# A change to a kernel

A Trainium2 kernel in Tile. Each change is traced through the code before it is run; then its result is given, and at the end why.

## The inputs

From the reference program:

~~~python
D_MODEL = 1024
BATCH = 1
SEQ = 1024
DEPTH = 1
CHUNK = 64
D_MIX = D_MODEL
N_GROUPS = 4
GW = D_MIX // N_GROUPS
HEAD_DIM = 64
N_HEADS_GROUP = GW // HEAD_DIM
ATTN_LEFT_CHUNKS = 8
N_BAND = ATTN_LEFT_CHUNKS + 1
REL_CLIP = 256
ATTN_SCALE = HEAD_DIM ** -0.5
NEG_INF = -1e30
RWKV_W_RANK = 32
RWKV_A_RANK = 32
RWKV_G_RANK = 64
RWKV_GN_EPS = HEAD_DIM * 1e-5
LRU_CONV = 4
LRU_C = 8.0
LRU_BLOCKS = N_HEADS_GROUP
LRU_BLOCK_DIM = GW // LRU_BLOCKS
ATTN_COLS = 3 * GW
HGRN_COLS = 4 * GW
RWKV_COLS = 3 * GW + RWKV_W_RANK + RWKV_A_RANK + RWKV_G_RANK
LRU_COLS = 2 * GW
D_IN = ATTN_COLS + HGRN_COLS + RWKV_COLS + LRU_COLS
MLP_HIDDEN = 4 * D_MODEL
RMS_EPS = 1e-6
kernel_name = 'hybrid_chunk_causal_block'
~~~

The reference program's inputs, by name, type and shape:

~~~text
x: float32 [1, 1024, 1024]
norm_mix_pre: float32 [1, 1024]
norm_mix_post: float32 [1, 1024]
norm_mlp_pre: float32 [1, 1024]
norm_mlp_post: float32 [1, 1024]
w_in: float32 [1, 1024, 3200]
w_out: float32 [1, 1024, 1024]
attn_rel_bias: float32 [1, 4, 513]
hgrn_lb_logits: float32 [1, 256]
hgrn_norm: float32 [1, 256]
rwkv_mu: float32 [1, 896]
rwkv_w0: float32 [1, 256]
rwkv_w2: float32 [1, 32, 256]
rwkv_a0: float32 [1, 256]
rwkv_a2: float32 [1, 32, 256]
rwkv_g2: float32 [1, 64, 256]
rwkv_k_k: float32 [1, 256]
rwkv_k_a: float32 [1, 256]
rwkv_r_k: float32 [1, 4, 64]
rwkv_ln_w: float32 [1, 256]
rwkv_ln_b: float32 [1, 256]
lru_conv_w: float32 [1, 4, 256]
lru_conv_b: float32 [1, 256]
lru_wa: float32 [1, 4, 64, 64]
lru_ba: float32 [1, 256]
lru_wx: float32 [1, 4, 64, 64]
lru_bx: float32 [1, 256]
lru_lambda: float32 [1, 256]
mlp_w1: float32 [1, 1024, 4096]
mlp_w2: float32 [1, 4096, 1024]
~~~

## The kernel

This version passes the check below. Parts that the changes do not touch are left out, as marked.

~~~python
import math
from contextlib import ExitStack
import concourse.bass as bass
import concourse.tile as tile
from concourse import mybir
from concourse._compat import with_exitstack
F32 = mybir.dt.float32
F32R = mybir.dt.float32r
BF16 = mybir.dt.bfloat16
I32 = mybir.dt.int32
AF = mybir.ActivationFunctionType
ALU = mybir.AluOpType
AX = mybir.AxisListType
MULT, ADD, SUB, MAX, MIN = ALU.mult, ALU.add, ALU.subtract, ALU.max, ALU.min
PSUM = bass.MemoryType.PSUM
DRAM = bass.MemoryType.DRAM
P = 128
D = 1024
SEQ = 1024
# ... lines 20 to 32 stand in the diff
for _name, _w in (("g_pre", 8), ("g_mlp", 8), ("mu", 7), ("w0", 2), ("a0", 2), ("k_k", 2), ("k_a", 2),
                  ("cw", 8), ("cb", 2), ("ba", 2), ("bx", 2), ("lam", 2)):
    VEC[_name] = _n
    _n += _w
NVEC = _n
W_LO, W_K, W_R, W_V = 2560, 2048, 1792, 2304
H_Q, H_F, H_I, H_G = 768, 1024, 1280, 1536
A_Q, A_K, A_V = 0, 256, 512
L_X, L_G = 2688, 2944
# ... lines 42 to 50 left out
def body(ctx: ExitStack, tc: tile.TileContext, A: dict, out: bass.AP, dbg=None, stop_after=None):
    nc = tc.nc
    V, S, G, T = nc.vector, nc.scalar, nc.gpsimd, nc.tensor
    const = ctx.enter_context(tc.tile_pool(name="const", bufs=1))
    dram = ctx.enter_context(tc.tile_pool(name="dram", bufs=1, space=DRAM))
    small = ctx.enter_context(tc.tile_pool(name="small", bufs=2))
    uid = [0]
    def nm(base):
        uid[0] += 1
        return f"{base}_{uid[0]}"
    def bank(name, tag="pa"):
        return psp.tile([P, 512], F32, tag=tag, name=nm(name), bufs=PB[tag])
    def load(name, shape, pool=const):
# ... lines 64 to 71 stand in the diff
    G.memset(bcol[:, 0:1], RMS_EPS)
# ... lines 73 to 78 stand in the diff
        return vecs[:, c:c + 1]
    consts = {}
    def load_consts():
        for name, shape in (("cmask", [P, 512]), ("masks", [P, 2 * P]), ("bones", [P, 2]), ("rkw", [P, 4]),
                            ("lo2", [P, 256]), ("lnw", [P, 256]), ("lnb", [P, 256]), ("hnorm", [P, 256]),
                            ("lgate", [P, 512])):
            consts[name] = load(name, shape, keep)
        lm = ub("lm")[:, 0:6 * CH]
        nc.sync.dma_start(lm, A["lmask"])
        lm8 = keep.tile([P, 6 * CH], mybir.dt.uint8, tag="lm8", name="lm8")
        V.tensor_copy(lm8[:], lm)
        consts["lmask"] = lm8
# ... lines 91 to 123 stand in the diff
        return mx.tile([P, 512], dt, tag="uc", name=nm(name), bufs=NC)
    def ud(name, dt=F32):
        return mx.tile([P, 512], dt, tag="ud", name=nm(name), bufs=ND)
    def ud3(name, w, dt=F32):
        return mx.tile([P, 512 // w, w], dt, tag="ud", name=nm(name), bufs=ND)
    def ub3(name, w, dt=F32):
# ... lines 130 to 135 stand in the diff
    hlast = [keep.tile([P, 1], F32, name=f"hlast{j}") for j in range(2)]
    kk = [keep.tile([P, SEQ], F32, name=f"kk{j}") for j in range(2)]
    vv = keep.tile([P, NK, 256], F32, name="vv")
    sp8 = keep.tile([P, 4], F32, name="sp8")
    zqs = [keep.tile([P, 4, 2, CH], F32, name=f"zq{i}") for i in range(2)]
    rs1 = keep.tile([P, 4], F32, name="rs1")
    hS = [keep.tile([P, CH], F32, name=f"hS{j}") for j in range(2)]
    wsrc = {}
    off = 0
    for c, w in win_groups():
        wsrc[c] = [A["win"][off + i] for i in range(w // P)]
        off += w // P
    x1d = dram.tile([SEQ, D], F32, name="x1d")
    mixd = [dram.tile([NK, P, TH], F32, name=f"mixd{i}") for i in range(2)]
    def norm_split(hf, xs, rb):
        hs = []
# ... lines 152 to 154 left out
            hi = hp.tile([P, TH], F32R, tag="hh", name=nm("hh"))
            lo = hp.tile([P, TH], F32R, tag="hl", name=nm("hl"), bufs=10)
# ... lines 157 to 160 left out
        h = hp.tile([P, TH], F32, tag="hl", name=nm("xT"), bufs=10)
        nc.sync.dma_start(h[:], A["xT"][:, k, hf * TH:(hf + 1) * TH])
        return h
    def inv_rms(pss, rs):
        S.activation(rs[:], pss, AF.Sqrt, bias=B_EPS, scale=1.0 / D)
        V.reciprocal(rs[:], rs[:])
    def spread(rs):
        rb = bank("rb", "fm")
        for t in range(4):
            dg = small.tile([P, P], F32, tag="pdg", name=nm("pdg"))
            V.tensor_scalar(dg[:], ident[:], rs[:, t:t + 1], None, MULT)
# ... lines 172 to 191 stand in the diff
        ss = small.tile([P, 4], F32, tag="prs", name=nm("prs"))
        for t in range(4):
            xt = wpool[0].tile([P, 1024], F32, tag="wr", name=nm("xsq"), bufs=2)
            nc.sync.dma_start(xt[:], A["x"][TH + t * P:TH + (t + 1) * P, :])
            S.activation(xt[:], xt[:], AF.Square, accum_out=ss[:, t:t + 1])
        inv_rms(ss[:], rs1)
    def prep1():
        xs = {k: xload(1, k) for k in range(2)}
        def get(k):
            h = xs[k]
            if k > 0 and k + 1 < NK:
                xs[k + 1] = xload(1, k + 1)
# ... lines 204 to 210 stand in the diff
            ks = slice(k * P, (k + 1) * P)
            T.matmul(ps[:], wh[:, ks], hi[:], start=(k == 0), stop=False)
            T.matmul(ps[:], wh[:, ks], lo[:], start=False, stop=False)
            T.matmul(ps[:], wl[:, ks], hi[:], start=False, stop=(k == NK - 1))
        return ps
    def proj_tm(hs, col):
        pss = [bank("tm", "fm") for _ in range(2)]
        for i, src in enumerate(wsrc[col]):
# ... lines 219 to 237 left out
        om = consts["om"]
        tmp = u("shtmp")
        S.activation(tmp[:], ps[:], AF.Identity, scale=om[:, j:j + 1])
        xs = u(name)
# ... lines 242 to 249 left out
        om = consts["om"]
# ... lines 251 to 257 left out
        al, be, kt, rt, vt = [], [], [], [], []
# ... lines 259 to 385 left out
        p1 = bank("p1")
# ... lines 387 to 391 left out
        T1 = u3("T1", 32)
# ... lines 393 to 395 left out
        p2 = bank("p2")
# ... lines 397 to 405 left out
        st = small.tile([P, 16, 6], F32, tag="st", name=nm("st"), bufs=1)
# ... lines 407 to 518 left out
    def to_mix(y, hf, f0, tile2k, ptag):
        for j in range(2):
            pm = bank("pm", ptag)
            for t in range(4):
                T.transpose(pm[:, t * P:(t + 1) * P], y[t // 2][:, t % 2, j * P:(j + 1) * P], ident[:])
            m = tile2k("mx")
            S.copy(m[:], pm[:])
            nc.sync.dma_start(mixd[hf][f0 + j], m[:])
# ... lines 527 to 547 stand in the diff
        for j in range(2):
            pq = proj_fm(hs, H_Q + j * P)
            q2 = ub("q2")
            S.activation(q2[:], pq[:], AF.Tanh, scale=0.5)
            V.scalar_tensor_tensor(q2[:], q2[:], 1.0, pq[:], ADD, MULT)
# ... lines 553 to 555 left out
        pi = proj_tm(hs, H_I)
# ... lines 557 to 559 left out
        pg = proj_tm(hs, H_G)
# ... lines 561 to 566 left out
        for j in range(2):
            key, cum, q2 = fq[j]
            G.tensor_tensor(gg[j][:], gg[j][:],
                            consts["hnorm"][:, j * P:(j + 1) * P].unsqueeze(1).to_broadcast([P, 4, P]), MULT)
            att = [ub3("att", P) for _ in range(2)]
# ... lines 572 to 589 stand in the diff
                for p in range(2):
                    r = slice(64 * p, 64 * p + 64)
                    up = lambda t: t[r].rearrange("p (t b two h) -> p t b two h", t=4, two=2, h=h)[:, :, :, 1, :]
                    V.tensor_tensor(zq[r, :, p, :].rearrange("p t (b h) -> p t b h", h=h), up(z), up(q2), MULT)
                pz = bank("pz", "ph")
                for t in range(4):
                    T.matmul(pz[:, t * P:(t + 1) * P], z[:, t * P:(t + 1) * P], zq[:, t, :, :].rearrange("p a b -> p (a b)"), start=True, stop=True)
                for p in range(2):
                    V.copy_predicated(att[p][:].rearrange("p t (b two h) -> p t b two h", two=2, h=h)[:, :, :, 1, :],
                                      lmask[:, li * CH:(li + 1) * CH].rearrange("p (b h) -> p b h", h=h).unsqueeze(1)
# ... lines 600 to 606 stand in the diff
            dots = small.tile([P, 4, 2], F32, tag="dots", name=nm("dots"))
            S.copy(dots[:], pdt[:, 0:8].rearrange("p (t h) -> p t h", h=2))
            qe = ub("qe")
            S.activation(qe[:], cum[:], AF.Exp)
            lamz = small.tile([P, 8], F32, tag="lamz", name=nm("lamz"))
            qe3, c38 = c3(qe[:]), c3(cum[:])
            S.copy(lamz[:], qe3[:, :, CH - 1])
            V.tensor_tensor(qe[:], qe[:], q2[:], MULT)
# ... lines 615 to 621 stand in the diff
            ket = ub3("ket", P)
            S.copy(ket[:], pke[:].rearrange("p (t f) -> p t f", f=P))
            sall = ub3("sall", CH)
            for cc in range(2):
                pin = bank("pin", "ph")
# ... lines 627 to 688 left out
            bias = mx.tile([P, 640], F32, tag="bias", name=nm("bias"), bufs=1)
# ... lines 690 to 711 left out
                pt = mx.tile([P, 5, P], F32, tag="pt", name=nm("pt"), bufs=2)
# ... lines 713 to 730 left out
    def lru_setup():
# ... lines 732 to 739 left out
        V.memset(w[2][:], 1.0 / 17)
        for n in (15, 13, 11, 9, 7, 5, 3, 1):
            V.tensor_tensor(w[2][:], w[2][:], w[1][:], MULT)
# ... lines 743 to 758 stand in the diff
                if hf:
# ... lines 760 to 824 stand in the diff
                        hi, lo = mhl[k]
                        tsl = slice(t * P, (t + 1) * P)
                        cs = slice(c * 512, (c + 1) * 512)
                        T.matmul(pss[t][:], hi[:, tsl], wh[:, cs], start=(k == 0), stop=False)
                        T.matmul(pss[t][:], hi[:, tsl], wl[:, cs], start=False, stop=False)
# ... lines 830 to 1008 stand in the diff
            load_consts()
            lru_setup()
# ... lines 1011 to 1028 stand in the diff
    f = {k: np.asarray(v) for k, v in inputs.items()}
    a = {}
    x = f["x"][0]
    a["x"] = x
    a["xT"] = x.T.reshape(NK, P, SEQ).transpose(1, 0, 2)
# ... lines 1034 to 1036 left out
        per = 1024 // w
# ... lines 1038 to 1042 left out
    cw = f["lru_conv_w"][0]
# ... lines 1044 to 1079 left out
    a["lgate"] = g.reshape(P, 512)
    rel = np.clip(np.arange(640)[None, :] - 512 - np.arange(P)[:, None], -256, 256) + 256
    ab = f["attn_rel_bias"][0][:, rel]
    ab[:, :CH, 576:] = -1e30
    ab[:, CH:, :CH] = -1e30
# ... lines 1085 to 1091 stand in the diff
    import concourse.bacc as bacc
    from concourse.bass_utils import run_bass_kernel_spmd
    a = pack(inputs)
# ... lines 1095 to 1102 left out
~~~

## The check

Each version is built for the chip and then run in the instruction-level simulator with its race detector on. The run must end, and the outputs must be finite and agree with the reference within bounds. A version can fail by a data race, a semaphore race, a deadlock, NaN or inf, wrong values, a read of memory that it has not written, or a refusal by the build. The simulator fills memory that was never written with NaN and refuses most reads of bytes that still belong to an earlier tile. Tile gives a tile its slot at its first write; tiles of one tag take their slots in the order in which the code first writes them, while other ready work may be reordered; a deadlock over slots is found when the kernel is built.

## Change 1, to the kernel above

~~~diff
--- before.py
+++ after.py
@@ -20,13 +20,19 @@
 TH = 512
 NK = 8
 NHID = 32
-NA, NB, NC, ND = 18, 13, 7, 5
+NA, NB, NC, ND = 18, 11, 5, 5
 PB = {"fm": 2, "pa": 2, "py": 1, "pb": 2, "ph": 1}
 CH = 64
 RMS_EPS = 1e-6
 GN_EPS = 64 * 1e-5
+GELU_C = math.sqrt(2.0 / math.pi)
 DECAY_C = math.exp(-0.5)
-ORDER = ("ALH", "HAL")
+PRIO_UP = 400
+NFILL = 4
+NWR, NHL, NHO, NS1, NHL2, NY = 4, 6, 2, 4, 4, 4
+GROUPS = (1, 3, 4, 4, 4)
+ORDER = ("RALH", "RHAL")
+PRIO = {"p1": 700, "R0": 0, "A0": 0, "L0": 0, "H0": 0, "R1": 200, "A1": 0, "L1": 200, "H1": 0}
 LEVELS = (32, 16, 8, 4, 2, 1)
 VEC = {}
 _n = 0
@@ -64,8 +70,8 @@
         t = pool.tile(shape, F32, tag=name, name=name)
         nc.sync.dma_start(t[:], A[name])
         return t
-    vecs = load("vecs", [P, NVEC])
-    ident = load("ident", [P, P])
+    vecs = const.tile([P, NVEC], F32, tag="vecs", name="vecs")
+    ident = const.tile([P, P], F32, tag="ident", name="ident")
     ones = const.tile([P, P], F32, tag="ones", name="ones")
     G.memset(ones[:], 1.0)
     bcol = const.tile([P, 4], F32, tag="bcol", name="bcol")
@@ -73,6 +79,8 @@
     G.memset(bcol[:, 1:2], -math.log(2.0))
     G.memset(bcol[:, 2:3], 4.0 * RMS_EPS)
     G.memset(bcol[:, 3:4], GN_EPS)
+    warm = const.tile([P, 1], F32, tag="warm", name="warm")
+    S.activation(warm[:], bcol[:, 0:1], AF.Sqrt)
     B_EPS, B_LN, B_4EPS, B_GN = (bcol[:, i:i + 1] for i in range(4))
     def vec(name, i=0):
         c = VEC[name] + i
@@ -91,33 +99,35 @@
         om = keep.tile([P, 25], F32, tag="om", name="om")
         V.tensor_scalar(om[:, 0:7], vecs[:, VEC["mu"]:VEC["mu"] + 7], -1.0, 1.0, MULT, ADD)
         V.tensor_scalar(om[:, 9:11], vecs[:, VEC["k_k"]:VEC["k_k"] + 2], -1.0, None, MULT)
-        V.tensor_scalar(om[:, 11:13], vecs[:, VEC["ba"]:VEC["ba"] + 2], -1.0, None, MULT)
         for i, name in ((13, "bx"), (15, "k_k"), (17, "k_a"), (21, "w0"), (23, "a0")):
             V.tensor_scalar(om[:, i:i + 2], vecs[:, VEC[name]:VEC[name] + 2], 0.5, None, MULT)
         V.tensor_scalar(om[:, 19:21], om[:, 17:19], -1.0, 1.0, MULT, ADD)
         consts["om"] = om
-    def wload(src):
+    def wload(src, eng=None):
         wp = wpool[0]
         raw = wp.tile([P, 1024], F32, tag="wr", name=nm("wr"), bufs=2)
         nc.sync.dma_start(raw[:], src)
         hi = wp.tile([P, 1024], F32R, tag="wh", name=nm("wh"))
         S.copy(hi[:], raw[:])
         lo = wp.tile([P, 1024], F32R, tag="wl", name=nm("wl"))
-        G.tensor_tensor(lo[:], raw[:], hi[:].bitcast(F32), SUB)
+        (eng or G).tensor_tensor(lo[:], raw[:], hi[:].bitcast(F32), SUB)
         return hi, lo
     def split(eng_lo, hi, lo, src, scale=None):
         S.copy(hi, src)
         eng_lo.tensor_tensor(lo, src, hi.bitcast(F32), SUB)
     part1 = ctx.enter_context(ExitStack())
     wpool = [part1.enter_context(tc.tile_pool(name="wp", bufs=2))]
-    psp = part1.enter_context(tc.tile_pool(name="psp", bufs=1, space=PSUM))
+    psp_ = ctx.enter_context(ExitStack())
+    psp = psp_.enter_context(tc.tile_pool(name="psp", bufs=1, space=PSUM))
     hp = part1.enter_context(tc.tile_pool(name="hp", bufs=8))
-    keep = part1.enter_context(tc.tile_pool(name="keep", bufs=1))
-    mx = part1.enter_context(tc.tile_pool(name="mx", bufs=2))
+    ma = part1.enter_context(tc.tile_pool(name="ma", bufs=2))
+    right = ctx.enter_context(ExitStack())
+    keep = right.enter_context(tc.tile_pool(name="keep", bufs=1, side="right"))
+    mx = right.enter_context(tc.tile_pool(name="mx", bufs=2, side="right"))
     def u(name, dt=F32):
-        return mx.tile([P, 512], dt, tag="ua", name=nm(name), bufs=NA)
+        return ma.tile([P, 512], dt, tag="ua", name=nm(name), bufs=NA)
     def u3(name, w, dt=F32):
-        return mx.tile([P, 512 // w, w], dt, tag="ua", name=nm(name), bufs=NA)
+        return ma.tile([P, 512 // w, w], dt, tag="ua", name=nm(name), bufs=NA)
     def ub(name, dt=F32):
         return mx.tile([P, 512], dt, tag="ub", name=nm(name), bufs=NB)
     def uc(name, dt=F32):
@@ -130,6 +140,7 @@
         return mx.tile([P, 512 // w, w], dt, tag="ub", name=nm(name), bufs=NB)
     def w4(name, shape):
         return mx.tile(shape, F32, tag="w4", name=nm(name), bufs=2)
+    early = {}
     lastc = keep.tile([P, 7], F32, name="lastc")
     cum_dummy = None
     x3c = [keep.tile([P, 3], F32, name=f"x3c{j}") for j in range(2)]
@@ -172,20 +183,24 @@
             T.matmul(rb[:, t * P:(t + 1) * P], ones[:], dg[:], start=True, stop=True)
         return rb
     def prep0():
-        xs = []
-        sq = [u("sqa") for _ in range(2)]
+        xs, sqs = [], []
         for k in range(NK):
             h = xload(0, k)
             xs.append(h)
-            if k == 0:
-                S.activation(sq[0][:], h[:], AF.Square)
-            else:
-                S.activation(sq[1][:], h[:], AF.Square)
-                V.tensor_tensor(sq[0][:], sq[0][:], sq[1][:], ADD)
+            sq = u("sqa")
+            S.activation(sq[:], h[:], AF.Square)
+            sqs.append(sq)
+            if k == 3:
+                nc.sync.dma_start(vecs[:], A["vecs"])
+                nc.sync.dma_start(ident[:], A["ident"])
+            if k:
+                V.tensor_tensor(sqs[0][:], sqs[0][:], sq[:], ADD)
+        for c in (W_LO, W_K):
+            early[c] = wload(wsrc[c][0])
         pss = bank("pst", "fm")
         rs = small.tile([P, 4], F32, tag="prs", name=nm("prs"))
         for t in range(4):
-            T.matmul(pss[:, t:t + 1], sq[0][:, t * P:(t + 1) * P], ones[:, 0:1], start=True, stop=True)
+            T.matmul(pss[:, t:t + 1], sqs[0][:, t * P:(t + 1) * P], ones[:, 0:1], start=True, stop=True)
         inv_rms(pss[:, 0:4], rs)
         return norm_split(0, lambda k: xs[k], spread(rs))
     def stats1():
@@ -204,7 +219,7 @@
             return h
         return norm_split(1, get, spread(rs1))
     def proj_fm(hs, col):
-        wh, wl = wload(wsrc[col][0])
+        wh, wl = early.pop(col) if col in early else wload(wsrc[col][0])
         ps = bank("fm", "fm")
         for k in range(NK):
             hi, lo = hs[k]
@@ -527,21 +542,19 @@
     def hgrn(hf, hs):
         lmask = consts["lmask"][:]
         fq, pfs = [], []
+        kp = mx.tile([P, 2, 512], F32, tag="kp", name=nm("kp"), bufs=1)
         for j in range(2):
             pf = proj_fm(hs, H_F + j * P)
-            ab = ub("fabs")
-            S.activation(ab[:], pf[:], AF.Abs)
-            S.activation(ab[:], ab[:], AF.Exp, scale=-1.0)
-            pfs.append((pf, ab))
-        for pf, ab in pfs:
-            S.activation(ab[:], ab[:], AF.Ln, bias=1.0)
+            S.activation(kp[:, j, :], pf[:], AF.Abs)
+            S.activation(kp[:, j, :], kp[:, j, :], AF.Exp, scale=-1.0)
+            pfs.append(pf)
+        S.activation(kp[:], kp[:], AF.Ln, bias=1.0)
         for j in range(2):
-            pf, ab = pfs[j]
+            pf, key = pfs[j], kp[:, j, :]
             lf = ub("lf")
-            V.scalar_tensor_tensor(lf[:], pf[:], 0.0, ab[:], MIN, SUB)
-            key = ab
-            V.tensor_tensor(key[:], lf[:], pf[:], SUB)
-            S.activation(key[:], key[:], AF.Exp, bias=B_LN)
+            V.scalar_tensor_tensor(lf[:], pf[:], 0.0, key, MIN, SUB)
+            V.tensor_tensor(key, lf[:], pf[:], SUB)
+            S.activation(key, key, AF.Exp, bias=B_LN)
             cum = ub("cum")
             V.tensor_tensor_scan(cum[:], consts["cmask"][:], lf[:], 0.0, MULT, ADD)
             fq.append((key, cum))
@@ -572,18 +585,18 @@
             for p in range(2):
                 G.memset(att[p][:], 0.0)
             for li, h in enumerate(LEVELS):
-                v4 = lambda t: t[:].rearrange("p (b two h) -> p b two h", two=2, h=h)
+                v4 = lambda t: t.rearrange("p (b two h) -> p b two h", two=2, h=h)
                 z = ub("z")
-                z4 = v4(z)
+                z4 = v4(z[:])
                 if h > 1:
-                    c4 = v4(cum)
+                    c4 = v4(cum[:])
                     ref = c4[:, :, 0, h - 1:h].to_broadcast([P, TH // (2 * h), h])
                     G.tensor_tensor(z4[:, :, 1, :], c4[:, :, 1, :], ref, SUB)
                     G.tensor_tensor(z4[:, :, 0, :], ref, c4[:, :, 0, :], SUB)
                     S.activation(z[:], z[:], AF.Exp)
                     V.tensor_tensor(z4[:, :, 0, :], z4[:, :, 0, :], v4(key)[:, :, 0, :], MULT)
                 else:
-                    G.tensor_tensor(z4[:, :, 1, :], v4(cum)[:, :, 1, :], v4(cum)[:, :, 0, :], SUB)
+                    G.tensor_tensor(z4[:, :, 1, :], v4(cum[:])[:, :, 1, :], v4(cum[:])[:, :, 0, :], SUB)
                     S.activation(z4[:, :, 1, :], z4[:, :, 1, :], AF.Exp)
                     G.tensor_copy(z4[:, :, 0, :], v4(key)[:, :, 0, :])
                 zq = zqs[li % 2]
@@ -600,7 +613,7 @@
                                       .to_broadcast([P, 4, CH // h, h]),
                                       pz[:].rearrange("p (t c b h) -> p t c b h", t=4, c=2, h=h)[:, :, p])
             dq = ub("dq")
-            G.tensor_tensor(dq[:], q2[:], key[:], MULT)
+            G.tensor_tensor(dq[:], q2[:], key, MULT)
             pdt = bank("pdt", "ph")
             for t in range(4):
                 T.matmul(pdt[:, 2 * t:2 * t + 2], dq[:, t * P:(t + 1) * P], consts["bones"][:], start=True, stop=True)
@@ -615,7 +628,7 @@
             ke = ub("ke")
             G.tensor_tensor(c3(ke[:]), c38[:, :, CH - 1:CH].to_broadcast([P, 8, CH]), c38, SUB)
             S.activation(ke[:], ke[:], AF.Exp)
-            V.tensor_tensor(ke[:], ke[:], key[:], MULT)
+            V.tensor_tensor(ke[:], ke[:], key, MULT)
             pke = bank("pke", "ph")
             for t in range(4):
                 T.transpose(pke[:, t * P:(t + 1) * P], ke[:, t * P:(t + 1) * P], ident[:])
@@ -743,16 +756,17 @@
             V.tensor_scalar(w[2][:], w[2][:], 1.0 / n, None, ADD)
         V.tensor_tensor(w[2][:], w[2][:], w[0][:], MULT)
         V.tensor_scalar(w[3][:], lam, -1.0, 0.0, MULT, MAX)
-        V.tensor_scalar(w[2][:], w[2][:], 16.0, None, MULT)
-        V.scalar_tensor_tensor(sp8[:, 0:2], w[3][:], 8.0, w[2][:], MULT, ADD)
+        V.tensor_scalar(w[2][:], w[2][:], 8.0, None, MULT)
+        V.scalar_tensor_tensor(sp8[:, 0:2], w[3][:], 4.0, w[2][:], MULT, ADD)
         V.tensor_scalar(sp8[:, 2:4], sp8[:, 0:2], -1.0, None, MULT)
     def lru(hf, hs):
         om = consts["om"]
         st = []
+        cvp = mx.tile([P, 2, TH], F32, tag="cvp", name=nm("cvp"), bufs=1)
         for j in range(2):
             px = proj_fm(hs, L_X + j * P)
-            cv = uc("cv")
-            S.activation(cv[:], px[:], AF.Identity, scale=vec("cw", 6 + j), bias=vec("cb", j))
+            cv = cvp[:, j, :]
+            S.activation(cv, px[:], AF.Identity, scale=vec("cw", 6 + j), bias=vec("cb", j))
             for i in (2, 1, 0):
                 sh = 3 - i
                 V.scalar_tensor_tensor(cv[:, sh:], px[:, 0:TH - sh], vec("cw", 2 * i + j), cv[:, sh:], MULT, ADD)
@@ -760,65 +774,71 @@
                     V.scalar_tensor_tensor(cv[:, 0:sh], x3c[j][:, i:3], vec("cw", 2 * i + j), cv[:, 0:sh], MULT, ADD)
             if hf == 0:
                 V.tensor_copy(x3c[j][:], px[:, TH - 3:TH])
-            gates = []
+            pgs = []
             for i in range(2):
                 pg = bank("plg", "ph")
-                T.matmul(pg[:], consts["lgate"][:, (2 * i + j) * P:(2 * i + j + 1) * P], cv[:], start=True, stop=True)
+                T.matmul(pg[:], consts["lgate"][:, (2 * i + j) * P:(2 * i + j + 1) * P], cv, start=True, stop=True)
                 g = uc("lg")
                 if i == 0:
-                    S.activation(g[:], pg[:], AF.Exp, scale=-1.0, bias=om[:, 11 + j:12 + j])
-                    V.tensor_scalar(g[:], g[:], 1.0, None, ADD)
-                    V.reciprocal(g[:], g[:])
+                    e = uc("le")
+                    V.tensor_scalar(e[:], pg[:], vec("ba", j), 0.0, ADD, MIN)
+                    S.activation(e[:], e[:], AF.Exp)
+                    S.activation(g[:], pg[:], AF.Abs, bias=vec("ba", j))
+                    S.activation(g[:], g[:], AF.Tanh, scale=0.5)
+                    V.scalar_tensor_tensor(g[:], g[:], 1.0, e[:], ADD, MULT)
                 else:
                     S.activation(g[:], pg[:], AF.Tanh, scale=0.5, bias=om[:, 13 + j:14 + j])
-                gates.append(g)
-            gr, gi = gates
+                pgs.append(g)
+            gr, gi = pgs
+            V.scalar_tensor_tensor(gi[:], gi[:], 1.0, cv, ADD, MULT)
             th = uc("lth")
             S.activation(th[:], gr[:], AF.Tanh, scale=sp8[:, j:j + 1])
             a = gr
             S.activation(a[:], gr[:], AF.Exp, scale=sp8[:, 2 + j:3 + j])
-            V.scalar_tensor_tensor(gi[:], gi[:], 1.0, cv[:], ADD, MULT)
-            sq = cv
-            S.activation(sq[:], a[:], AF.Square)
-            V.scalar_tensor_tensor(sq[:], sq[:], 1.0, th[:], ADD, MULT)
-            st.append((a, gi, sq))
-        for a, gi, sq in st:
-            S.activation(sq[:], sq[:], AF.Sqrt, scale=0.25)
+            S.activation(cv, a[:], AF.Square)
+            V.scalar_tensor_tensor(cv, cv, 1.0, th[:], ADD, MULT)
+            st.append((a, gi, cv))
+        S.activation(cvp[:], cvp[:], AF.Sqrt, scale=0.25)
         for j in range(2):
             a, gi, sq = st[j]
-            V.tensor_tensor(gi[:], gi[:], sq[:], MULT)
-            hh = sq
-            V.tensor_tensor_scan(hh[:], a[:], gi[:], 0.0 if hf == 0 else hlast[j][:], MULT, ADD)
+            V.tensor_tensor(gi[:], gi[:], sq, MULT)
+            V.tensor_tensor_scan(sq, a[:], gi[:], 0.0 if hf == 0 else hlast[j][:], MULT, ADD)
             if hf == 0:
-                G.tensor_copy(hlast[j][:], hh[:, TH - 1:TH])
-        pgs = [proj_fm(hs, L_G + j * P) for j in range(2)]
+                G.tensor_copy(hlast[j][:], sq[:, TH - 1:TH])
         for j in range(2):
-            S.activation(st[j][1][:], pgs[j][:], AF.Gelu_apprx_tanh)
-        for j in range(2):
-            ge, hh = st[j][1], st[j][2]
-            V.tensor_tensor(hh[:], hh[:], ge[:], MULT)
+            pg = proj_fm(hs, L_G + j * P)
+            a, w, hh = st[j]
+            S.activation(w[:], pg[:], AF.Square)
+            V.tensor_scalar(w[:], w[:], GELU_C * 0.044715, GELU_C, MULT, ADD)
+            V.tensor_tensor(w[:], w[:], pg[:], MULT)
+            S.activation(w[:], w[:], AF.Tanh)
+            V.scalar_tensor_tensor(w[:], w[:], 1.0, pg[:], ADD, MULT)
+            V.scalar_tensor_tensor(hh, hh, 0.5, w[:], MULT, MULT)
             if dbg:
-                dbg(f"yd{hf}{j}", hh)
-            nc.sync.dma_start(mixd[hf][6 + j], hh[:])
-    def out0():
-        gm = [u("gpost1") for _ in range(2)]
-        for n in range(2):
-            nc.sync.dma_start(gm[n][:], A["gpost"][:, n * 512:(n + 1) * 512])
-        ss = small.tile([P, 4, 2], F32, tag="oss0", name="oss0", bufs=1)
-        rs = small.tile([P, 4], F32, tag="ors0", name="ors0", bufs=1)
+                dbg(f"yd{hf}{j}", cvp[:, j:j + 1, :])
+            nc.sync.dma_start(mixd[hf][6 + j], hh)
+    gm = []
+    def out_load(hf):
         mhl = []
         for k in range(NK):
             m = hp.tile([P, TH], F32, tag="hl", name=nm("mraw"), bufs=10)
-            nc.sync.dma_start(m[:], mixd[0][k])
+            nc.sync.dma_start(m[:], mixd[hf][k])
             hi = hp.tile([P, TH], F32R, tag="hh", name=nm("mh"))
             lo = hp.tile([P, TH], F32R, tag="hl", name=nm("ml"), bufs=10)
             split(V, hi[:], lo[:], m[:])
             mhl.append((hi, lo))
+        return mhl
+    def out_mm(hf, mhl):
+        if hf == 0:
+            for n in range(2):
+                gm.append(u("gpost"))
+                nc.sync.dma_start(gm[n][:], A["gpost"][:, n * 512:(n + 1) * 512])
+        ss = small.tile([P, 4, 2], F32, tag="oss", name=nm("oss"))
         ys = {}
         for n in range(2):
             pss = [bank("po", "fm" if t < 2 else "pa") for t in range(4)]
             for k2 in range(4):
-                wh, wl = wload(A["wout"][n, k2])
+                wh, wl = wload(A["wout"][n, k2], V if hf else G)
                 for t in range(4):
                     for c in range(2):
                         k = 2 * k2 + c
@@ -830,179 +850,301 @@
                         T.matmul(pss[t][:], lo[:, tsl], wh[:, cs], start=False, stop=(k == NK - 1))
             for t in range(4):
                 y = u("yo")
-                V.tensor_copy(y[:], pss[t][:])
-                junk = u("junk")
-                S.activation(junk[:], pss[t][:], AF.Square, accum_out=ss[:, t, n:n + 1])
-                ys[t, n] = y
+                S.activation(y[:], pss[t][:], AF.Square, accum_out=ss[:, t, n:n + 1])
+                if n == 0:
+                    V.tensor_copy(y[:], pss[t][:])
+                ys[t, n] = (y, y if n == 0 else pss[t])
+        return ys, ss
+    def residual(hf, ys, ss):
+        rs = small.tile([P, 4], F32, tag="ors", name=nm("ors"))
+        V.tensor_tensor(rs[:], ss[:, :, 0], ss[:, :, 1], ADD)
+        inv_rms(rs[:], rs)
+        s2 = small.tile([P, 4, 2], F32, tag="oss", name=nm("oss"))
         for t in range(4):
-            V.tensor_tensor(rs[:, t:t + 1], ss[:, t, 0:1], ss[:, t, 1:2], ADD)
-        inv_rms(rs[:], rs)
+            r = slice(hf * TH + t * P, hf * TH + (t + 1) * P)
+            for n in (1, 0):
+                ns = slice(n * 512, (n + 1) * 512)
+                y, src = ys[t, n]
+                xt = u("xres")
+                nc.sync.dma_start(xt[:], A["x"][r, ns])
+                V.scalar_tensor_tensor(y[:], src[:], rs[:, t:t + 1], gm[n][:], MULT, MULT)
+                (V if n else G).tensor_tensor(y[:], y[:], xt[:], ADD)
+                nc.sync.dma_start(x1d[r, ns], y[:])
+                S.activation(xt[:], y[:], AF.Square, accum_out=s2[:, t, n:n + 1])
+        r2 = small.tile([P, 4], F32, tag="mrs", name=nm("mrs"))
+        V.tensor_tensor(r2[:], s2[:, :, 0], s2[:, :, 1], ADD)
+        inv_rms(r2[:], r2)
         for t in range(4):
             for n in range(2):
+                y = ys[t, n][0]
+                if n:
+                    V.tensor_scalar(y[:], y[:], r2[:, t:t + 1], None, MULT)
+                else:
+                    S.mul(y[:], y[:], r2[:, t:t + 1])
+    def part2():
+        right.close()
+        pw1 = ctx.enter_context(tc.tile_pool(name="pw1", bufs=1, side="right", reuse_waits="tile"))
+        ctx2 = ctx.enter_context(ExitStack())
+        pb0 = ctx2.enter_context(tc.tile_pool(name="pb0", bufs=1, side="right", reuse_waits="tile"))
+        raw0_ = ctx2.enter_context(ExitStack())
+        praw0 = raw0_.enter_context(tc.tile_pool(name="praw0", bufs=1, side="right", reuse_waits="tile"))
+        raw0 = [praw0.tile([P, TH], F32, name=f"raw0{k}") for k in range(NK)]
+        B1 = [(pb0.tile([P, TH], F32R, name=f"b1h{k}"), pb0.tile([P, TH], F32R, name=f"b1l{k}")) for k in range(NK)]
+        def raw(name):
+            return pw1.tile([P, 1024], F32, tag="wr", name=nm(name), bufs=NWR)
+        nhl = [0]
+        hl2 = []
+        def hl(name):
+            nhl[0] += 1
+            if hl2 and nhl[0] % (NHL + NHL2) >= NHL:
+                t = hl2[0].tile([P, 2, 512], F32R, tag="hl2", name=nm(name), bufs=NHL2)
+            else:
+                t = pw1.tile([P, 2, 512], F32R, tag="hl", name=nm(name), bufs=NHL)
+            return t
+        def parts(src, name, eng):
+            t = hl(name)
+            S.copy(t[:, 0, :], src)
+            eng.tensor_tensor(t[:, 1, :], src, t[:, 0, :].bitcast(F32), SUB)
+            return t[:, 0, :], t[:, 1, :]
+        hd = [dram.tile([2, P, SEQ], F32, name=f"hd{p}") for p in range(NHID // 2)]
+        def mm1(ps, w, b, start, stop):
+            wh, wl = w
+            for k in range(4):
+                ks = slice(k * P, (k + 1) * P)
+                bh, bl = b[k]
+                T.matmul(ps[:], wh[:, ks], bh[:], start=(start and k == 0), stop=False, skip_group_check=True)
+                T.matmul(ps[:], wh[:, ks], bl[:], start=False, stop=False, skip_group_check=True)
+                T.matmul(ps[:], wl[:, ks], bh[:], start=False, stop=(stop and k == 3), skip_group_check=True)
+        def relu2(dst, src):
+            S.activation(dst, src, AF.Relu)
+            S.activation(dst, dst, AF.Square)
+        def ho(name):
+            return pw1.tile([P, SEQ], F32, tag="ho", name=nm(name), bufs=NHO)
+        def up_first(p):
+            r0 = raw("w1")
+            nc.sync.dma_start(r0[:], A["w1"][2 * p])
+            w = [parts(r0[:, i * 512:(i + 1) * 512], "w11", G) for i in range(2)]
+            a = bankm("pa_")
+            mm1(a, w[0], B1[0:4], True, True)
+            s1 = pw1.tile([P, 512], F32, tag="s1", name=nm("s1"), bufs=NS1)
+            S.copy(s1[:], a[:])
+            return r0, a, s1, w[1]
+        def up_c11(a, w):
+            mm1(a, w, B1[4:8], False, True)
+            h = ho("ho")
+            S.activation(h[:, 0:512], a[:], AF.Relu)
+            V.scalar_tensor_tensor(h[:, 0:512], a[:], 0.0, h[:, 0:512], MAX, MULT)
+            return h
+        def up_rest(p, r0, a, s1, w12, h0, Bt):
+            B22, T1, T2, T3, T4 = Bt
+            r1 = raw("w1")
+            nc.sync.dma_start(r1[:], A["w1"][2 * p + 1])
+            A11, A12, A21, A22 = r0[:, 0:512], r0[:, 512:], r1[:, 0:512], r1[:, 512:]
+            sa = psc.tile([P, 512], F32, tag="sa", name=nm("sa"), bufs=2)
+            G.tensor_tensor(sa[:], A21, A22, ADD)
+            c = bankm("pc_")
+            mm1(c, parts(sa[:], "s1", G), T1, True, True)
+            s5 = psc.tile([P, 512], F32, tag="s5", name=nm("s5"), bufs=2)
+            S.copy(s5[:], c[:])
+            V.tensor_tensor(sa[:], sa[:], A11, SUB)
+            b = bankm("pb_")
+            mm1(b, parts(sa[:], "s2", G), T2, True, True)
+            s6 = psc.tile([P, 512], F32, tag="s6", name=nm("s6"), bufs=2)
+            V.tensor_tensor(s6[:], s1[:], b[:], ADD)
+            V.tensor_tensor(A21, A11, A21, SUB)
+            d = bankm("pd_")
+            mm1(d, parts(A21, "s3", G), T3, True, True)
+            V.tensor_tensor(s5[:], s5[:], d[:], ADD)
+            if h0 is None:
+                h0 = up_c11(a, w12)
+            V.tensor_tensor(A12, A12, sa[:], SUB)
+            mm1(c, parts(A12, "s4", V), B22, False, True)
+            V.tensor_tensor(h0[:, 512:], s6[:], c[:], ADD)
+            relu2(h0[:, 512:], h0[:, 512:])
+            nc.sync.dma_start(hd[p][0], h0[:])
+            mm1(d, parts(A22, "w22", V), T4, False, True)
+            h1 = ho("ho")
+            V.tensor_tensor(h1[:, 0:512], s6[:], d[:], ADD)
+            V.tensor_tensor(h1[:, 512:], s5[:], s6[:], ADD)
+            relu2(h1[:], h1[:])
+            nc.sync.dma_start(hd[p][1], h1[:])
+        y0, ss0 = out_mm(0, out_load(0))
+        m1 = out_load(1)
+        residual(0, y0, ss0)
+        def h2t(ys, k, newbank):
+            ps = newbank("h2")
+            for t in range(4):
+                T.transpose(ps[:, t * P:(t + 1) * P], ys[t, k // 4][0][:, (k % 4) * P:(k % 4 + 1) * P], ident[:])
+            return ps
+        for k in range(NK):
+            ps = h2t(y0, k, lambda n: bank(n, "pb"))
+            S.mul(raw0[k][:], ps[:], vec("g_mlp", k))
+            S.copy(B1[k][0][:], raw0[k][:])
+            V.scalar_tensor_tensor(B1[k][1][:], ps[:], vec("g_mlp", k), B1[k][0][:].bitcast(F32), MULT, SUB)
+        y1, ss1 = out_mm(1, m1)
+        residual(1, y1, ss1)
+        psp_.close()
+        ps2 = ctx.enter_context(tc.tile_pool(name="ps2", bufs=1, space=PSUM, reuse_waits="tile"))
+        def bankm(name):
+            return ps2.tile([P, 512], F32, tag="m", name=nm(name), bufs=8)
+        fst = []
+        def fill(p):
+            r0, a, s1, w12 = up_first(p)
+            fst.append((r0, a, s1, w12, up_c11(a, w12)))
+        with tc.high_priority(offset=PRIO_UP):
+            for p in range(NFILL):
+                fill(p)
+        part1.close()
+        pb1_ = ctx2.enter_context(ExitStack())
+        pb1 = pb1_.enter_context(tc.tile_pool(name="pb1", bufs=1, reuse_waits="tile"))
+        raw1_ = pb1_.enter_context(ExitStack())
+        praw1 = raw1_.enter_context(tc.tile_pool(name="praw1", bufs=1, reuse_waits="tile"))
+        raw1 = [praw1.tile([P, TH], F32, name=f"raw1{k}") for k in range(NK)]
+        Bt = [[(pb1.tile([P, TH], F32R, name=f"bt{i}h{k}"), pb1.tile([P, TH], F32R, name=f"bt{i}l{k}"))
+               for k in range(4)] for i in range(5)]
+        def bsplit(i, k, src, eng):
+            split(eng, Bt[i][k][0][:], Bt[i][k][1][:], src)
+        for k in range(4):
+            g0, g1 = vec("g_mlp", k), vec("g_mlp", k + 4)
+            b12, b22 = raw1[k][:], raw1[k + 4][:]
+            b11, b21 = raw0[k][:], raw0[k + 4][:]
+            pt = h2t(y1, k, bankm)
+            S.mul(b12, pt[:], g0)
+            V.scalar_tensor_tensor(b11, pt[:], g0, b11, MULT, SUB)
+            bsplit(1, k, b11, V)
+            pt = h2t(y1, k + 4, bankm)
+            S.mul(b22, pt[:], g1)
+            V.scalar_tensor_tensor(b11, pt[:], g1, b11, MULT, SUB)
+            bsplit(2, k, b11, G)
+        for k in range(4):
+            b12, b22 = raw1[k][:], raw1[k + 4][:]
+            b11, b21 = raw0[k][:], raw0[k + 4][:]
+            G.tensor_tensor(b12, b22, b12, SUB)
+            bsplit(3, k, b12, V)
+            bsplit(0, k, b22, G)
+            V.tensor_tensor(b11, b21, b11, SUB)
+            bsplit(4, k, b11, V)
+        raw1_.close()
+        raw0_.close()
+        psc = pb1_.enter_context(tc.tile_pool(name="psc", bufs=1, reuse_waits="tile"))
+        for p in range(NHID // 2):
+            if p < NFILL:
+                up_rest(p, *fst[p], Bt)
+            else:
+                r0, a, s1, w12 = up_first(p)
+                up_rest(p, r0, a, s1, w12, None, Bt)
+        ctx2.close()
+        p2 = ctx.enter_context(tc.tile_pool(name="p2", bufs=1, reuse_waits="tile"))
+        hl2.append(p2)
+        acc = [[p2.tile([P, 512], F32, name=f"acc{i}{t}") for t in range(4)] for i in range(7)]
+        nraw = [0]
+        def raw2(name):
+            i = nraw[0] // 4 % (NY + 1)
+            nraw[0] += 1
+            if i == 0:
+                return raw(name)
+            return p2.tile([P, 1024], F32, tag="wr2", name=nm(name), bufs=4 * NY)
+        def tsum(name):
+            return p2.tile([P, 512], F32, tag="ts", name=nm(name), bufs=8)
+        def group(g, ps_, last):
+            ab = []
+            for p in ps_:
+                a0, a1, b0, b1 = (raw2(n) for n in ("ha", "ha", "wb", "wb"))
+                nc.sync.dma_start(a0[:], hd[p][0])
+                nc.sync.dma_start(a1[:], hd[p][1])
+                nc.sync.dma_start(b0[:], A["w2"][2 * p])
+                nc.sync.dma_start(b1[:], A["w2"][2 * p + 1])
+                lo, hi = slice(0, 512), slice(512, 1024)
+                ab.append(dict(A11=a0[:, lo], A21=a0[:, hi], A12=a1[:, lo], A22=a1[:, hi],
+                               B11=b0[:, lo], B12=b0[:, hi], B21=b1[:, lo], B22=b1[:, hi]))
+            def tt(eng, q, o, x, y, op):
+                if o not in q:
+                    q[o] = tsum(o)[:]
+                eng.tensor_tensor(q[o], q[x], q[y], op)
+            order = (0, 1, 4, 5, 2, 6, 3) if last else (0, 4, 5, 6, 1, 2, 3)
+            for i in order:
+                banks = [bankm("q") for _ in range(4)]
+                for n, (p, q) in enumerate(zip(ps_, ab)):
+                    if i == 4:
+                        tt(V, q, "S", "A21", "A22", ADD)
+                        tt(V, q, "T", "B12", "B11", SUB)
+                    elif i == 5:
+                        tt(V, q, "S", "S", "A11", SUB)
+                        tt(V, q, "T", "B22", "T", SUB)
+                    elif i == 6:
+                        tt(V, q, "A21", "A11", "A21", SUB)
+                        tt(V, q, "B12", "B22", "B12", SUB)
+                    elif i == 2:
+                        tt(V, q, "S", "A12", "S", SUB)
+                    elif i == 3:
+                        tt(V, q, "T", "B21", "T", SUB)
+                    x, y = (("A11", "B11"), ("A12", "B21"), ("S", "B22"), ("A22", "T"), ("S", "T"), ("S", "T"),
+                            ("A21", "B12"))[i]
+                    ah, al = parts(q[x], "a2", G)
+                    bh, bl = parts(q[y], "b2", ENGB[i])
+                    for t in range(4):
+                        tsl = slice(t * P, (t + 1) * P)
+                        o = banks[t][:]
+                        T.matmul(o, ah[:, tsl], bh, start=(n == 0), stop=False, skip_group_check=True)
+                        T.matmul(o, ah[:, tsl], bl, start=False, stop=False, skip_group_check=True)
+                        T.matmul(o, al[:, tsl], bh, start=False, stop=(n == len(ps_) - 1), skip_group_check=True)
+                for t in range(4):
+                    if g == 0:
+                        S.copy(acc[i][t][:], banks[t][:])
+                    else:
+                        V.tensor_tensor(acc[i][t][:], acc[i][t][:], banks[t][:], ADD)
+                if last:
+                    finish(i)
+        def add(t, o, x, y):
+            V.tensor_tensor(acc[o][t][:], acc[x][t][:], acc[y][t][:], ADD)
+        gmt = []
+        def finish(i):
+            if i == 0:
+                m = raw("gmlp")
+                nc.sync.dma_start(m[:], A["gmlp"])
+                gmt.append(m)
+            for t in range(4):
+                if i == 1:
+                    add(t, 1, 0, 1)
+                elif i == 4:
+                    pass
+                elif i == 5:
+                    add(t, 5, 5, 0)
+                    add(t, 0, 5, 4)
+                elif i == 2:
+                    add(t, 2, 0, 2)
+                    rows_out(t, acc[1][t], acc[2][t])
+                elif i == 6:
+                    add(t, 4, 6, 0)
+                    add(t, 5, 5, 6)
+                elif i == 3:
+                    add(t, 3, 3, 5)
+                    rows_out(4 + t, acc[3][t], acc[4][t])
+        def rows_out(t, c0, c1):
+            r = slice(t * P, (t + 1) * P)
+            gm = gmt[0]
+            ss = small.tile([P, 4], F32, tag="fss", name=nm("fss"), bufs=4)
+            xt = raw("x1r")
+            nc.sync.dma_start(xt[:], x1d[r, :])
+            for n, c in ((1, c1), (0, c0)):
                 ns = slice(n * 512, (n + 1) * 512)
-                y = ys[t, n]
-                xt = u("xres")
-                nc.sync.dma_start(xt[:], A["x"][t * P:(t + 1) * P, ns])
-                V.scalar_tensor_tensor(y[:], y[:], rs[:, t:t + 1], gm[n][:], MULT, MULT)
-                V.tensor_tensor(y[:], y[:], xt[:], ADD)
-                nc.sync.dma_start(x1d[t * P:(t + 1) * P, ns], y[:])
-    def part2():
-        p2 = ctx.enter_context(tc.tile_pool(name="p2", bufs=1, reuse_waits="tile"))
-        ps2 = ctx.enter_context(tc.tile_pool(name="ps2", bufs=8, space=PSUM, reuse_waits="tile"))
-        wpool[0] = ctx.enter_context(tc.tile_pool(name="wp2", bufs=4, reuse_waits="tile"))
-        def bank2(name):
-            return ps2.tile([P, 512], F32, tag="ps2", name=nm(name))
-        def t512(tag, name, dt=F32):
-            return p2.tile([P, 512], dt, tag=tag, name=nm(name), bufs=2)
-        def hid(tag, name, dt=F32R):
-            return p2.tile([P, SEQ], dt, tag=tag, name=nm(name), bufs=6)
-        h2 = [(p2.tile([P, SEQ], F32R, name=f"h2h{k}"), p2.tile([P, SEQ], F32R, name=f"h2l{k}")) for k in range(NK)]
-        acc = [p2.tile([P, D], F32, name=f"acc{t}") for t in range(8)]
-        gm = p2.tile([P, D], F32, tag="gm", name="gpost")
-        nc.sync.dma_start(gm[:], A["gpost"])
-        junk = p2.tile([P, D], BF16, name="junk2")
-        def rows(t):
-            return slice(t * P, (t + 1) * P)
-        sst = small.tile([P, 2, 4], F32, tag="oss", name="oss", bufs=1)
-        def proj_out(hf):
-            ss = sst
-            mhl = []
-            for k2 in range(4):
-                hi, lo = hid("hidh", "mh"), hid("hidl", "ml")
-                for kk in range(2):
-                    cs = slice(kk * 512, (kk + 1) * 512)
-                    m = t512("hsq", "mraw")
-                    nc.sync.dma_start(m[:], mixd[hf][2 * k2 + kk])
-                    split(V, hi[:, cs], lo[:, cs], m[:])
-                mhl.append((hi, lo))
-            for n in range(2):
-                ns = slice(n * 512, (n + 1) * 512)
-                pss = [bank2("po") for t in range(4)]
-                for k2 in range(4):
-                    wh, wl = wload(A["wout"][n, k2])
-                    hi, lo = mhl[k2]
-                    for t in range(4):
-                        for kk in range(2):
-                            k = 2 * k2 + kk
-                            tsl = slice(kk * 512 + t * P, kk * 512 + (t + 1) * P)
-                            cs = slice(kk * 512, (kk + 1) * 512)
-                            T.matmul(pss[t][:], hi[:, tsl], wh[:, cs], start=(k == 0), stop=False)
-                            T.matmul(pss[t][:], hi[:, tsl], wl[:, cs], start=False, stop=False)
-                            T.matmul(pss[t][:], lo[:, tsl], wh[:, cs], start=False, stop=(k == NK - 1))
-                for t in range(4):
-                    S.copy(acc[4 * hf + t][:, ns], pss[t][:])
-                    S.activation(junk[:, ns], pss[t][:], AF.Square, accum_out=ss[:, n, t:t + 1])
-        def residual(hf):
-            ss = sst
-            rs = small.tile([P, 4], F32, tag="ors", name=nm("ors"))
-            V.tensor_tensor(rs[:], ss[:, 0, :], ss[:, 1, :], ADD)
-            inv_rms(rs[:], rs)
-            for t in range(4):
-                a = acc[4 * hf + t]
-                for n in range(2):
-                    ns = slice(n * 512, (n + 1) * 512)
-                    xt = t512("rl", "xres")
-                    nc.sync.dma_start(xt[:], A["x"][rows(4 * hf + t), ns])
-                    V.scalar_tensor_tensor(a[:, ns], a[:, ns], rs[:, t:t + 1], gm[:, ns], MULT, MULT)
-                    V.tensor_tensor(a[:, ns], a[:, ns], xt[:], ADD)
-                nc.sync.dma_start(x1d[rows(4 * hf + t), :], a[:])
-        def normed(hf):
-            ss = small.tile([P, 4], F32, tag="mss", name=nm("mss"))
-            for t in range(4):
-                a = acc[4 * hf + t]
-                if hf == 0:
-                    nc.sync.dma_start(a[:], x1d[rows(t), :])
-                S.activation(junk[:], a[:], AF.Square, accum_out=ss[:, t:t + 1])
-            r2 = small.tile([P, 4], F32, tag="mrs", name=nm("mrs"))
-            inv_rms(ss[:], r2)
-            for t in range(4):
-                a = acc[4 * hf + t]
-                V.tensor_scalar(a[:], a[:], r2[:, t:t + 1], None, MULT)
-        def to_h2(hf):
-            for k in range(NK):
-                ps = bank2("h2")
-                for t in range(4):
-                    T.transpose(ps[:, t * P:(t + 1) * P], acc[4 * hf + t][:, k * P:(k + 1) * P], ident[:])
-                hi, lo = (z[:, hf * TH:(hf + 1) * TH] for z in h2[k])
-                S.mul(hi, ps[:], vec("g_mlp", k))
-                V.scalar_tensor_tensor(lo, ps[:], vec("g_mlp", k), hi.bitcast(F32), MULT, SUB)
-        NG = 4
-        NGRP = NHID // NG
-        def up(w, hh, hl, n):
-            wh, wl = w
-            cs = slice(n * 512, (n + 1) * 512)
-            ps = bank2("m1")
-            for k in range(NK):
-                ks = slice(k * P, (k + 1) * P)
-                T.matmul(ps[:], wh[:, ks], h2[k][0][:, cs], start=(k == 0), stop=False)
-                T.matmul(ps[:], wh[:, ks], h2[k][1][:, cs], start=False, stop=False)
-                T.matmul(ps[:], wl[:, ks], h2[k][0][:, cs], start=False, stop=(k == NK - 1))
-            rl = t512("rl", "rl")
-            S.activation(rl[:], ps[:], AF.Relu)
-            hs_ = t512("hsq", "hsq")
-            V.scalar_tensor_tensor(hs_[:], ps[:], 0.0, rl[:], MAX, MULT)
-            S.copy(hh[:, cs], hs_[:])
-            G.tensor_tensor(hl[:, cs], hs_[:], hh[:, cs].bitcast(F32), SUB)
-        def down(g, t, n, ws, hids):
-            cs = slice(n * 512, (n + 1) * 512)
-            tsl = rows(t)
-            ps = bank2("m2")
-            for c in range(NG):
-                wh, wl = ws[c // 2]
-                wsl = slice((c % 2) * 512, (c % 2 + 1) * 512)
-                hh, hl = hids[c]
-                T.matmul(ps[:], hh[:, tsl], wh[:, wsl], start=(c == 0), stop=False)
-                T.matmul(ps[:], hh[:, tsl], wl[:, wsl], start=False, stop=False)
-                T.matmul(ps[:], hl[:, tsl], wh[:, wsl], start=False, stop=(c == NG - 1))
-            if g == 0:
-                V.tensor_copy(acc[t][:, cs], ps[:])
-            else:
-                V.tensor_tensor(acc[t][:, cs], acc[t][:, cs], ps[:], ADD)
-        normed(0)
-        proj_out(1)
-        to_h2(0)
-        residual(1)
-        normed(1)
-        w1s = [wload(A["w1"][c]) for c in range(NG)]
-        hids = [(hid("hidh", "hidh"), hid("hidl", "hidl")) for _ in range(NG)]
-        for c in range(NG):
-            up(w1s[c], *hids[c], 0)
-        to_h2(1)
-        for c in range(NG):
-            up(w1s[c], *hids[c], 1)
-        for g in range(NGRP):
-            if g > 0:
-                hids = []
-                for c in range(NG):
-                    w = wload(A["w1"][g * NG + c])
-                    hids.append((hid("hidh", "hidh"), hid("hidl", "hidl")))
-                    for n in range(2):
-                        up(w, *hids[c], n)
-            if g < NGRP - 1:
-                for n in range(2):
-                    ws = [wload(A["w2"][g, n, k2]) for k2 in range(NG // 2)]
-                    for t in range(8):
-                        down(g, t, n, ws, hids)
-        gm = p2.tile([P, D], F32, tag="gm", name="gmlp")
-        nc.sync.dma_start(gm[:], A["gmlp"])
-        g = NGRP - 1
-        ws = [[wload(A["w2"][g, n, k2]) for k2 in range(NG // 2)] for n in range(2)]
-        for t in range(8):
-            ss = small.tile([P, 4], F32, tag="fss", name=nm("fss"), bufs=4)
-            for n in range(2):
-                ns = slice(n * 512, (n + 1) * 512)
-                down(g, t, n, ws[n], hids)
-                S.activation(junk[:, ns], acc[t][:, ns], AF.Square, accum_out=ss[:, n:n + 1])
+                junk = tsum("junk")
+                S.activation(junk[:], c[:], AF.Square, accum_out=ss[:, n:n + 1])
+                V.tensor_tensor(c[:], c[:], gm[:, ns], MULT)
             V.tensor_tensor(ss[:, 2:3], ss[:, 0:1], ss[:, 1:2], ADD)
             S.activation(ss[:, 3:4], ss[:, 2:3], AF.Sqrt, bias=B_EPS, scale=1.0 / D)
             V.reciprocal(ss[:, 3:4], ss[:, 3:4])
-            for n in range(2):
+            for n, c in ((1, c1), (0, c0)):
                 ns = slice(n * 512, (n + 1) * 512)
-                xt = t512("rl", "x1r")
-                nc.sync.dma_start(xt[:], x1d[rows(t), ns])
-                V.scalar_tensor_tensor(acc[t][:, ns], acc[t][:, ns], ss[:, 3:4], gm[:, ns], MULT, MULT)
-                V.tensor_tensor(acc[t][:, ns], acc[t][:, ns], xt[:], ADD)
-                nc.sync.dma_start(out[rows(t), ns], acc[t][:, ns])
+                V.scalar_tensor_tensor(c[:], c[:], ss[:, 3:4], xt[:, ns], MULT, ADD)
+                nc.sync.dma_start(out[r, ns], c[:])
+        ENGB = (G, G, V, V, V, G, V)
+        p = 0
+        for g, n in enumerate(GROUPS):
+            group(g, range(p, p + n), g == len(GROUPS) - 1)
+            p += n
+    def early_by(n):
+        return tc.high_priority(offset=n) if n else ExitStack()
     for hf in range(2):
         if hf == 0:
             hs = prep0()
@@ -1011,18 +1153,15 @@
             for zq in zqs:
                 G.memset(zq[:], 0.0)
         else:
-            hs = prep1()
-        rwkv(hf, hs)
-        if hf == 0:
-            stats1()
-        if stop_after == f"rwkv{hf}":
-            return
+            with early_by(PRIO["p1"]):
+                hs = prep1()
         for f in ORDER[hf]:
-            {"A": attention, "L": lru, "H": hgrn}[f](hf, hs)
+            with early_by(PRIO[f + str(hf)]):
+                {"R": rwkv, "A": attention, "L": lru, "H": hgrn}[f](hf, hs)
+            if f == "R" and hf == 0:
+                stats1()
         if stop_after == f"mix{hf}":
             return
-    out0()
-    part1.close()
     part2()
 def pack(inputs):
     import numpy as np
@@ -1085,7 +1224,7 @@
     a["abias"] = ab
     a["wout"] = f["w_out"][0].reshape(4, 2, P, 2, 512).transpose(3, 0, 2, 1, 4).reshape(2, 4, P, 1024)
     a["w1"] = f["mlp_w1"][0].reshape(NK, P, NHID, P).transpose(2, 1, 0, 3).reshape(NHID, P, 1024)
-    a["w2"] = (f["mlp_w2"][0].reshape(8, 2, 2, P, 2, 512).transpose(0, 4, 1, 3, 2, 5).reshape(8, 2, 2, P, 1024))
+    a["w2"] = f["mlp_w2"][0].reshape(NHID, P, D)
     a["gpost"], a["gmlp"] = bc(f["norm_mix_post"][0]), bc(f["norm_mlp_post"][0])
     return {k: np.ascontiguousarray(v) for k, v in a.items()}
 def kernel(**inputs):
~~~

### Trace

1. The diff, hunk by hunk.
 - Constants: NB 13→11, NC 7→5; new `NFILL = 4`, `NWR, NHL, NHO, NS1, NHL2, NY = 4, 6, 2, 4, 4, 4`, GROUPS, PRIO.
 - `vecs` and `ident` become bare tiles, loaded in prep0; a `warm` activation is added.
 - The om columns 11:13 are dropped; wload takes an engine.
 - Pools: `ma` on the left, `keep` and `mx` on the right, PSUM in its own stack.
 - prep0: eight `sqa` tiles, `early` weight loads; proj_fm pops them.
 - hgrn: one `kp` pair tile; `key` becomes an AP.
 - lru: `cvp` pair tile, a new sigmoid, halved sp8, gelu by Tanh.
 - out_load, out_mm and residual replace out0.
 - part2 is new: a seven-product scheme for both MLP matmuls, with pools pw1, pb0, praw0, pb1, praw1, psc, p2 and ps2.
 - Driver: ORDER now includes R, with priorities; pack changes the layout of w2.

2. Moved loads: is `vecs` or `ident` read before it is written? The DMAs are issued inside prep0 at `k == 3`. `spread(rs)` and norm_split come later in prep0, and `load_consts()` and `lru_setup()` come after prep0. `bcol` is set before `warm` reads column 0. Closed.

3. `early` holds two wh/wl pairs, and the tags wh and wl have bufs=2. A third wload would have to wait until one of the two pairs is popped and its matmuls are done. The order of projections in rwkv is left out, so nothing is decided here.

4. The lru sigmoid: e = exp(min(x,0)) and g = (tanh(|x|/2)+1)·e. For x ≥ 0 this is 1+tanh(x/2) = 2σ(x). For x < 0 it is 2σ(|x|)·e^x = 2σ(x). The gate doubled, and sp8 went from 16 and 8 to 8 and 4, so the products `scale=sp8` are unchanged. `gi` reads cv before the Square overwrites cv. The gelu is 0.5·x·(1+tanh(c·x+c·0.044715·x³)), in the right order. Each Vector instruction there has at most one PSUM input, within the limit the Trainium skill gives on its PSUM page.

5. Tag uc with 5 slots in lru: j=0 leaves a and gi (2). For j=1 the first writes are e, g, gi, th. With e, g and gi that makes five; th takes the slot of e, freed by the `scalar_tensor_tensor` into g, or of an older th. No circle in lru. In hgrn the two `fabs` tiles left tag ub, matching 13→11.

6. out_mm and residual on tag ua (18): gm 2 + y0 8 leaves 8 for `xres`, each freed at its Square. y1 takes 8 after y0 and its xres are finished, again 2+8+8. The PSUM banks of n=1 are held as `pss[t]` until residual reads them, before the next out_mm needs them. The write of y by Square and then by `tensor_copy` is an ordered write pair on one tile. Closed.

7. Reads of y1 after `part1.close()`: do raw1 and Bt overwrite y1? part1 holds wp 24 KiB + hp 36 + ma 36 = 96; pb1 is 20·2·2 = 80 and praw1 16, also 96. So the new tiles do lie over y1. The first raw1 write waits for the release of the tile on its own bytes (`reuse_waits="tile"`); if that is a y1 tile, its release waits for the four `h2t(y1, ...)` calls that read it. The eight `h2t(y1, ...)` calls need eight banks of tag m with bufs=8, so all eight can be written without an evacuation, provided the fill's banks are freed; those free at `up_c11`. That condition depends on the fill finishing, taken up in step 9.

8. The algebra of the up product: raw0 becomes T1 = B12−B11, then T2 = B22−T1, then T4 = B21−T2; raw1 becomes T3 = B22−B12. sa is A21+A22, then minus A11. c = P5 then +P3, d = P7 then +P4, s6 = P1+P6. C12 = s6+c, C21 = s6+d, C22 = s5+s6 with s5 = P5+P7. These are the right sums. A12 is split into `w12` before it is overwritten. Restarting accumulation into c and d with `start=False` adds where the first matmul set the bits, which matches the PSUM page.

9. Slots during the fill. `for p in range(NFILL): fill(p)` with NFILL = 4. Each fill runs `r0 = raw("w1")`, which is `pw1.tile([P, 1024], F32, tag="wr", ..., bufs=NWR)` with NWR = 4. Trip 0 takes wr slot 0, trip 1 slot 1, trip 2 slot 2, trip 3 slot 3. Each r0 goes into `fst`. Is any r0 finished with at that point? `up_rest(p, *fst[p], Bt)` cuts `A11, A12` from r0 and uses them later: `V.tensor_tensor(sa[:], sa[:], A11, SUB)`, `V.tensor_tensor(A21, A11, A21, SUB)` and `V.tensor_tensor(A12, A12, sa[:], SUB)`. So none of the four is released before its own up_rest.

10. First trip of the main loop, p = 0 < NFILL: up_rest begins with `r1 = raw("w1")` and `nc.sync.dma_start(r1[:], A["w1"][2 * p + 1])`. This is the fifth wr tile on four slots. It can only take the slot of r0 of pair 0, 1, 2 or 3. The release of r0 of pair 0 waits for `sa` minus A11, where sa comes from `G.tensor_tensor(sa[:], A21, A22, ADD)`, which reads r1 of pair 0. Pairs 1 to 3 wait for their own r1, written later under the same tag, hence behind this one. Does other code free a slot? No other `raw(` call precedes it in part2, and pw1 stays open. Reordering of ready work does not help, since r1 is not ready and everything that could free a slot needs an r1. The circle is closed.

11. Tag ho has a tighter picture too: `NHO = 2` while fill writes four h0 tiles in up_c11. h0 of pair 2 waits for the store of h0 of pair 0, and that store sits in up_rest(0), after the blocked r1. So the third fill already stops, its bank a stays held, and the condition of step 7 also hangs on the same circle. s1 with NS1 = 4 fits the four fills.

12. Space in the down phase: p2 is acc 56 + wr2 64 + ts 16 + hl2 16 = 152 KiB; pw1 is 16+24+8+8 = 56; the sum is 208 KiB, 212,992 bytes, before const and small. The Trainium skill gives about 208 KiB usable after a 16 KiB descriptor scratch. The kernel's setup of the builder is in left-out lines, and every printed DMA is on sync, so the scratch actually reserved is not shown. A refusal for space is possible but not settled by the printed lines.

13. Weighing: the algebra, the lru and hgrn rewrites and the moved loads hold. The space total is a doubt resting on an unseen line. The wr circle is certain on every schedule: four r0 tiles fill four slots, and the fifth, r1 of pair 0, is needed before any of them can be released. The forecast is that the build finds a deadlock over slots.

Verdict before the run: it deadlocks (chance of passing: 3 in 100).

### Result

The version was refused by the build.

~~~text
ValueError: Not enough space for pool "p2" with 152 kb per partition, max_allocated=0 in MemoryType.SB. There was 148.03125 kb per partition left
  Pool allocated at kernel.py:1037
  line 1239, in kernel: body(tc, aps, o)
~~~

## Trying a fix

Step 12 counted the message's 152 kb for p2 beside 56 for pw1; 148.03125 kb remained, 3.96875 too few. Two fewer s1 tiles free 4 kb. `NFILL` at 2 also breaks steps 9 to 11's circle on wr and ho, and makes two s1 enough.

~~~diff
--- before.py
+++ after.py
@@ -29,6 +29,6 @@
 DECAY_C = math.exp(-0.5)
 PRIO_UP = 400
-NFILL = 4
-NWR, NHL, NHO, NS1, NHL2, NY = 4, 6, 2, 4, 4, 4
+NFILL = 2
+NWR, NHL, NHO, NS1, NHL2, NY = 4, 6, 2, 2, 4, 4
 GROUPS = (1, 3, 4, 4, 4)
 ORDER = ("RALH", "RHAL")
~~~

pw1 falls to 52 kb, so p2 should find 152.03125 kb for its 152, a margin of only 32 bytes. Two fills hold two of four wr slots and both ho slots; r1 of pairs 0 and 1 fits, and h0 of pair 0 is stored before its h1. The third s1 follows the s6 of pair 0. Deadlocks elsewhere, slots in left-out lines and numerical bounds stay as risks behind the refusal, yet the traced algebra holds. Chance of passing: 77 in 100.

The patched version passed the check.

The run confirms that the pools fit with `NS1` at 2 and that no slot deadlock remains with `NFILL` at 2; it was not run on a chip. The patch cures the space fault for the check. It gives up two of the four prefetched pairs and two `s1` buffers, and keeps the rest of the change. `NFILL` sizes no tile, so by the sums it is `NS1` that gives the 4 kb back. No version with `NS1` at 2 and `NFILL` still at 4 was run, so the slot circle was never seen as a failure.

## Why change 1 failed

The deciding rule is the one about room: a pool must fit in the bytes per partition that the pools still open leave. It comes from the SBUF size that the Trainium skill gives on its SBUF page, less `const`, `small` and `pw1`. Before the change the last phase held `p2` at 158 KiB and `wp2` at 40, 198 in all. No `pw1` stayed open beside them, so they fitted.

On a chip. The build refuses this version, so no program exists and nothing reaches a chip.

The trace in hindsight. Step 12 had the right sums, then left the limit open as "possible but not settled by the printed lines". It rested the doubt on how much scratch the builder reserves, and did not add up the remaining pools. `ident` and `ones` alone take 1024 bytes and two `pdg` tiles another 1024, so the total already exceeds 208 KiB.

Step 13 then ranked the slot circle first. The refusal names a pool's allocation and no slot, so the build stopped here without reporting any deadlock.

The circles of steps 9 to 11 are not refuted by this run and look real in the code: four `r0` fill four `wr` slots, and two `ho` slots cannot hold four `h0`. No run showed them as a failure. The patched version has neither: two `r0` leave two `wr` slots for `r1`, and two `h0` fit in `ho`, the first being stored before the `h1` of its pair is written.

To carry over. When new pools nearly fill SBUF, add every pool still open at that point in bytes, the small constant and statistics tiles too, against the usable space of about 208 KiB. Rank a refusal at a pool's allocation ahead of a slot deadlock found in scheduling.
